# A change to a kernel

A Trainium2 kernel in raw Bass. Each change is traced through the code before it is run; then its result is given, and at the end why.

## The inputs

From the reference program:

~~~python
D_MODEL = 1024
BATCH = 1
SEQ = 1024
DEPTH = 1
DEC_BATCH = 8
DEC_SEQ = 4
PAST_LEN = 4096
PAGE_SIZE = 128
POOL_WINDOWS = (2, 4, 8, 16)
N_POOL_GROUPS = len(POOL_WINDOWS)
POOL_WIDTH = D_MODEL // 2
POOL_GROUP = POOL_WIDTH // N_POOL_GROUPS
POOL_HIST = max(POOL_WINDOWS) - 1
ATTN_GROUPS = ((128, 1), (512, 4), (2048, 16))
N_ATTN_GROUPS = len(ATTN_GROUPS)
HEAD_DIM = 64
HEADS_PER_GROUP = D_MODEL // 256
GROUP_WIDTH = HEADS_PER_GROUP * HEAD_DIM
ROPE_THETA = 10000.0
QB = 128
D_FF = 11 * D_MODEL // 4
CONV_W = 3
RMS_EPS = 1e-6
GATE_OFF = POOL_WIDTH + 3 * N_ATTN_GROUPS * GROUP_WIDTH
IN_WIDTH = GATE_OFF + 2 * D_MODEL
kernel_name = 'hybrid_pool_dilated_attn_convffn_step'
_drawn_inputs = setup_inputs
def setup_inputs(seed: int = 0) -> dict:
    key = jax.random.key(seed)
    ks = iter(jax.random.split(key, 32))
    def nrm(shape, scale):
        return scale * jax.random.normal(next(ks), shape, jnp.float32)
    wb = [min(w, PAST_LEN) for w, _ in ATTN_GROUPS]
    kvs = (DEPTH, DEC_BATCH)
    hd = (HEADS_PER_GROUP, HEAD_DIM)
    return {
        'x_prompt': nrm((BATCH, SEQ, D_MODEL), 1.0),
        'x_sample': nrm((DEC_BATCH, DEC_SEQ, D_MODEL), 1.0),
        'state_pool': nrm((DEPTH, DEC_BATCH, POOL_HIST, POOL_WIDTH), 1.0),
        'cache_k_w128': nrm(kvs + (wb[0],) + hd, 1.0),
        'cache_v_w128': nrm(kvs + (wb[0],) + hd, 1.0),
        'cache_k_w512': nrm(kvs + (wb[1],) + hd, 1.0),
        'cache_v_w512': nrm(kvs + (wb[1],) + hd, 1.0),
        'cache_k_w2048': nrm(kvs + (wb[2],) + hd, 1.0),
        'cache_v_w2048': nrm(kvs + (wb[2],) + hd, 1.0),
        'state_ffn_conv': nrm((DEPTH, DEC_BATCH, CONV_W - 1, 2 * D_FF), 1.0),
        'norm_mix_pre': 1.0 + nrm((DEPTH, D_MODEL), 0.05),
        'norm_mix_post': 1.0 + nrm((DEPTH, D_MODEL), 0.05),
        'norm_ffn_pre': 1.0 + nrm((DEPTH, D_MODEL), 0.05),
        'norm_ffn_post': 1.0 + nrm((DEPTH, D_MODEL), 0.05),
        'w_in': nrm((DEPTH, D_MODEL, IN_WIDTH), D_MODEL ** -0.5),
        'b_gate': nrm((DEPTH, 2 * D_MODEL), 0.1),
        'pool_w': nrm((DEPTH, N_POOL_GROUPS, POOL_GROUP, POOL_GROUP), POOL_GROUP ** -0.5),
        'pool_scale': 1.0 + nrm((DEPTH, POOL_WIDTH), 0.1),
        'w_branch_pool': nrm((DEPTH, POOL_WIDTH, D_MODEL), POOL_WIDTH ** -0.5),
        'w_branch_attn': nrm((DEPTH, GROUP_WIDTH, D_MODEL), GROUP_WIDTH ** -0.5),
        'w_out': nrm((DEPTH, D_MODEL, D_MODEL), D_MODEL ** -0.5),
        'ffn_w_up': nrm((DEPTH, D_MODEL, 2 * D_FF), D_MODEL ** -0.5),
        'ffn_conv_w': nrm((DEPTH, CONV_W, 2 * D_FF), CONV_W ** -0.5),
        'ffn_conv_b': nrm((DEPTH, 2 * D_FF), 0.02),
        'ffn_w_down': nrm((DEPTH, D_FF, D_MODEL), D_FF ** -0.5),
    }
def setup_inputs(seed=0):
    import zlib
    import numpy as np
    out = dict(_drawn_inputs(seed))
    spreads = {}
    factors = {'ffn_conv_b': 3.542}
    for name, (base, spread) in spreads.items():
        noise = np.random.default_rng([zlib.crc32(name.encode()), seed]).standard_normal(out[name].shape)
        drawn = base * np.exp(spread * noise) if base else spread * noise
        out[name] = __import__('jax').numpy.asarray(drawn.astype(out[name].dtype))
    for name, factor in factors.items():
        out[name] = (out[name] * factor).astype(out[name].dtype)
    return out
~~~

## The kernel

This version passes the check below. Parts that the changes do not touch are left out, as marked.

~~~python
from contextlib import ExitStack
import numpy as np
import concourse.bass as bass
from concourse import mybir
F32 = mybir.dt.float32
F32R = mybir.dt.float32r
ALU = mybir.AluOpType
ACT = mybir.ActivationFunctionType
AX_X = mybir.AxisListType.X
P = 128
D = 1024
KC = D // P
# ... lines 13 to 15 left out
T = TP + TS
# ... lines 17 to 19 left out
WINDOWS = ((128, 1), (512, 4), (2048, 16))
# ... lines 21 to 35 left out
HALF, BH, HK = T // 2, T // 4, KC // 2
# ... lines 37 to 52 left out
    both = np.concatenate([cos, -sin, sin], axis=1)
# ... lines 54 to 69 left out
def build(nc, io):
    ctx = ExitStack()
    with ctx:
# ... lines 73 to 150 left out
        Z = sb.end()
# ... lines 152 to 232 left out
        h2_hi, h2_f = at(Z)("h2_hi", [P, KC, T], F32R), at(Z)("h2_f", [P, KC, T])
# ... lines 234 to 240 left out
        t_lo = {1: h2_hi[:, 0:HK, HALF:T], 2: h2_lo[:, 0:HK, HALF:T], 3: h1_lo[:, 0:HK, :], 4: h1_lo[:, HK:KC, :]}
        RIGHT = {1: (h2_hi[:, 0:HK, 0:HALF], h2_lo[:, 0:HK, 0:HALF]), 2: (h2_hi[:, HK:KC, 0:HALF], h2_lo[:, HK:KC, 0:HALF]),
                 3: (h2_hi[:, HK:KC, HALF:T], h2_lo[:, HK:KC, HALF:T]), 4: (t_hi[4], t_lo[4]), 5: (t_hi[1], t_lo[1]),
# ... lines 244 to 270 left out
        RING = TW + 2 * 4 * KC * P
        wr_hi = [at(RING + 4 * KC * P * i)(f"wr_hi{i}", [P, HK, P], F32R) for i in range(4)]
# ... lines 273 to 289 left out
        PS = ctx.enter_context(nc.psum_tensor("PS", [P, 8, 512], F32))
# ... lines 291 to 304 left out
        caches = [(io[f"cache_k_w{w}"][0].rearrange("b w h d -> b w (h d)"),
                   io[f"cache_v_w{w}"][0].rearrange("b w h d -> b w (h d)")) for w, _ in WINDOWS]
        outs = {(n, g, s): io[f"{n}{WINDOWS[g][0]}_{s}"][0].rearrange("b w h d -> b w (h d)")
# ... lines 308 to 354 left out
        ht_done = [sem(f"ht_done{n}") for n in range(2)]
# ... lines 356 to 470 left out
        def _(sp):
# ... lines 472 to 510 left out
            def cached(which, g, b):
                _, dil = WINDOWS[g]
# ... lines 513 to 653 left out
            with sp.Fori(0, NB) as b:
                for a, name in ((0, "k"), (1, "v")):
                    load_up(b * 2 + (a + 1))
                    load_history(b * 2 + (a + 1))
                    for g, (w, _) in enumerate(WINDOWS):
# ... lines 659 to 715 left out
        def _(pool):
# ... lines 717 to 774 left out
            for g, (w, _) in enumerate(WINDOWS):
# ... lines 776 to 839 left out
        def _(pe):
# ... lines 841 to 846 left out
            def turn_tile(u, tiles, n, s, bank):
                pe.wait_ge(hn_ready[u], n + 1)
                pe.wait_ge(ht_done[u], n + 1)
# ... lines 850 to 858 left out
            def v_slot(g, n):
# ... lines 860 to 864 left out
                if g == 0:
                    pe.wait_ge(ht_done[0], n + 1 + 2)
# ... lines 867 to 916 left out
            def turn_probs(g, u):
# ... lines 918 to 921 left out
                for h in range(NH):
                    for _, blk in blocks_of(g, u):
# ... lines 924 to 927 left out
            def weigh_values(g, u):
# ... lines 929 to 935 left out
                for h in range(NH):
                    for _, blk in blocks:
# ... lines 938 to 1058 left out
                pe.transpose(PS[:, 6, NG * P:NG * P + DH], oT[:, :], ident[0:DH, 0:DH]).then_inc(s_turned, 1)
            def turn_sample():
                pe.wait_ge(s_rows_in, 16 * (NG * NH + 2 * NT * NH + 1))
                pe.wait_ge(c_lo, 4 + 1)
                for c in range(2):
                    last = pe.transpose(PS[:, 7, c * TS:(c + 1) * TS], sat[:, c * P:(c + 1) * P], ident[0:TS, 0:TS])
                last.then_inc(c_turned, 1)
            def branch(j, bank):
                if j == 0:
                    pe.wait_ge(ba_split, 2)
                    pe.wait_ge(c_lo, 5 + 1)
                    pe.wait_ge(sga_done, 1)
                elif j < KC - 1:
                    pe.wait_ge(ba_used, j)
                else:
                    pe.wait_ge(sga_done, KC)
                for k in range(2):
                    for n, (w, x) in enumerate(((ba_hi, attnT_hi), (ba_hi, attnT_lo), (ba_lo, attnT_hi))):
                        for b in range(NBLK):
                            last = pe.matmul(PS[:, bank + b, 0:BW], w[:, k, j * P:(j + 1) * P], x[:, k, b * BW:(b + 1) * BW],
                                             start=(k == 0 and n == 0), stop=(k == 1 and n == 2))
                last.then_inc(ba_done, 1)
            pe.wait_ge(merge_done, KC + 1)
            pe.wait_ge(p_nat, 1)
            channels(PAIR_GA, 0, KC, hT_hi, hT_lo, sig_done, KC + 1,
                     {1: turn_heads, 3: lambda: turn_attn(0), 6: lambda: turn_attn(1)})
            channels(PAIR_GA, 1, KC, hT_hi, hT_lo, merge_done, KC + 1,
                     {1: lambda: turn_attn(2), 4: lambda: turn_attn(3), 7: turn_sample})
            branch(0, 0)
            for j in range(2, KC):
                channels(PAIR_GA + j // 2, j % 2, KC, hT_hi, hT_lo, sga_done, j, first=3)
                branch(j - 1, 0)
            branch(KC - 1, 3)
            def out_tile(i):
                t0, rows = tile_of(ORDER[i])
                if i:
                    pe.wait_ge(mg_done, i + 2)
                pe.wait_ge(o_x2, i + 1)
                for k in range(KC):
                    if i == 0:
                        pe.wait_ge(wo_lo_done, k + 1)
                        pe.wait_ge(mg_done, 1 if k < KC - 2 else 2)
                    if i == 0 and k == 0:
                        pe.wait_ge(ba_used, KC - 1)
                    hi, lo = (mg_hi[i % 2] if i else mg_first)[:, k, 0:rows], mg_lo[:, k, t0:t0 + rows]
                    for j, (x, w) in enumerate(((hi, wo_hi), (hi, wo_lo), (lo, wo_hi))):
                        for b in range(2):
                            last = pe.matmul(PS[0:rows, 2 * (i % 2) + b, :], x, w[:, k, b * 512:(b + 1) * 512],
                                             start=(k == 0 and j == 0), stop=(k == KC - 1 and j == 2))
                last.then_inc(o_mm, 1)
            def turn_out(i):
                rows, bank = tile_of(ORDER[i])[1], 6 if i == 8 else 4 + 2 * (i % 2)
                pe.wait_ge(hn_ready[1], i + 1)
                pe.wait_ge(ht_done[1], i + 2 if i == 8 else i + 1)
                for c in range(KC):
                    last = pe.transpose(PS[:, bank + c // 4, (c % 4) * P:(c % 4) * P + rows],
                                        row[0:rows, c * P:(c + 1) * P], ident[0:rows, 0:rows])
                last.then_inc(ht_turned[1], 1)
            for i in range(NTILE):
                out_tile(i)
                if i:
                    turn_out(i - 1)
            def turn_tails(f):
                pe.wait_ge(ctail_done, f * 2 + 2)
                pe.wait_ge(cnat_done, f)
                for a in range(2):
                    last = pe.transpose(PS[0:2 + 2 * NB, 7, a * P:(a + 1) * P], ctail[a][:, :], ident[:, :])
                last.then_inc(ctail_t, 1)
            def turn_history(f):
                pe.wait_ge(chist_in, f * 16 + 16)
                pe.wait_ge(cedge, f)
                for a in range(2):
                    last = pe.transpose(PS[:, 6, a * P:(a + 1) * P], chist[:, a, :], ident[:, :])
                last.then_inc(chist_t, 1)
            def product(n, q, slot, bank, blocks=(0, 1)):
                hi, lo = RIGHT[n]
                pe.wait_ge(w_lo, q + (U0 + 1))
                for k in range(HK):
                    for j, (w, x) in enumerate(((wr_hi, hi), (wr_hi, lo), (wr_lo, hi))):
                        for b in blocks:
# ... lines 1139 to 1144 stand in the diff
                    pe.wait_ge(c_out, f * 7 + (U0 - 4))
                product(1, q, slot[0], 2).then_inc(p_done, 1)
                if first:
                    pe.wait_ge(o_step, 2 * NTILE)
                else:
# ... lines 1150 to 1161 stand in the diff
                    pe.wait_ge(t_lo_done, U0 + 3)
                    product(7, q + 3, slot[3], 2, (1,)).then_inc(p_done, 1)
                    pe.wait_ge(t_sums, TS0 + 8)
                else:
                    product(6, q + 2, slot[2], 4).then_inc(p_done, 1)
                    turn_history(f)
                    pe.wait_ge(u_out, f + (U0 + 1))
                    product(7, q + 3, slot[3], 2).then_inc(p_done, 1)
                pe.wait_ge(c_out, f * 7 + (U0 + 1))
                product(4, q + 4, slot[4], 0).then_inc(p_done, 1)
                if first:
                    pe.wait_ge(t_lo_done, U0 + 5)
                else:
                    turn_tails(f - 1)
                pe.wait_ge(c_out, f * 7 + (U0 + 2))
                product(5, q + 5, slot[5], 4).then_inc(p_done, 1)
                pe.wait_ge(c_out, f * 7 + (U0 + 4))
                product(3, q + 6, slot[6], 0).then_inc(p_done, 1)
            pe.wait_ge(ht_done[1], 7 + 2)
            up(0, 0, True)
            with pe.Fori(0, (FC - 2) // 4) as i:
                for r in range(1, 5):
                    up(i * 4 + r, r % 4)
            up(FC - 1, (FC - 1) % 4)
            pe.wait_ge(c_out, 7 * FC - 1 + U0)
            for G in range(3):
                tiles = [(3 * G + x, (3 * G + x) % 4, x * P) for x in range(3)]
                def part(f, n, pair, t0):
                    slot, rows = (G * FC + f) % NWD, tile_of(n)[1]
                    if n == 8:
                        passes = ((2 * TS, wd_hi), (TS, wd_lo))
                        for j, (both, w) in enumerate(passes if f < FC - 1 else passes[::-1]):
                            for b in range(2):
                                mm = pe.matmul(PS[0:both, 2 * pair + b, :], as_hi[slot][:, t0:t0 + both], w[slot][:, b * 512:(b + 1) * 512],
                                               start=(f == 0 and j == 0), stop=(f == FC - 1 and j == 1))
                        return mm
                    for j, (x, w) in enumerate(((as_hi, wd_hi), (as_hi, wd_lo), (as_lo, wd_hi))):
                        for b in range(2):
                            mm = pe.matmul(PS[0:rows, 2 * pair + b, :], x[slot][:, t0:t0 + rows], w[slot][:, b * 512:(b + 1) * 512],
                                           start=(f == 0 and j == 0), stop=(f == FC - 1 and j == 2))
                    return mm
                for f in range(FC - LATE):
                    pe.wait_ge(wd_lo_done, G * FC + f + 1)
                    for n, pair, t0 in [tiles[1], tiles[2], tiles[0]] if G == 0 else tiles:
                        if f == 0 and n == 0:
                            pe.wait_ge(c_out, 7 * FC + U0)
                        if f == 0 and n == 3:
                            pe.wait_ge(cnat_done, FC)
                        if f == 0 and n >= 4:
                            pe.wait_ge(f_free, n - 3)
                        mm = part(f, n, pair, t0)
                    mm.then_inc(wd_used, 1)
                    if G == 0 and f == 2:
                        turn_tails(FC - 1)
                late = [tiles[DOWN_ORDER[3 * G + x] - 3 * G] for x in range(3)]
                for x, (n, pair, t0) in enumerate(late):
                    for f in range(FC - LATE, FC):
                        pe.wait_ge(wd_lo_done, G * FC + f + 1)
                        mm = part(f, n, pair, t0)
                        if x == 2:
                            mm.then_inc(wd_used, 1)
                        elif f == FC - 1:
                            mm.then_inc(f_mm, 1)
        @block.scalar
        def _(act):
            def credit(s, n):
                act.nop().then_inc(s, n)
            credit(ss_done, 1)
            credit(sig_done, 1)
            def split_turned(u, n):
                t0, c0 = (TP, OWN) if n == 8 else (n * P, 0)
                bank = 2 + 2 * u + 2 * (n % 2)
                act.wait_ge(ht_turned[u], n + 1 + 2)
                act.activation(hT_hi[:, :, t0:t0 + P - c0],
                               PS[:, bank:bank + 2, :].rearrange("p b (c t) -> p (b c) t", t=P)[:, :, c0:P],
                               ACT.Copy).then_inc(ht_hi[u], 1)
                if n == 8:
                    for h in range(2):
                        act.activation(smp[h][:, :, 0:TS], PS[:, bank + h, :].rearrange("p (c t) -> p c t", t=P)[:, :, c0:P],
                                       ACT.Copy).then_inc(ht_hi[u], 1)
            act.dma_start(ident[:, :], io["c_ident"]).then_inc(ident_in, 16)
            act.dma_start(gb[:, :], io["norm_mix_pre"][0].partition_broadcast(P)).then_inc(gain_in, 16)
            act.wait_ge(pool_set, 1)
# ... lines 1245 to 1458 left out
            def out_turned(i):
# ... lines 1460 to 1464 left out
                if front:
                    act.activation(h1[:, :, t0:t0 + front], both[:, :, 0:front], ACT.Copy)
                    act.activation(h2_hi[:, 0:HK, t0:t0 + front], both[:, 0:HK, 0:front], ACT.Copy)
                act.activation(h2_hi[:, HK:KC, t0:t0 + rows], both[:, HK:KC, 0:rows], ACT.Copy).then_inc(ht_hi[1], 1)
            def split_weights(q, slot, src):
                if not isinstance(q, int) or q >= 4:
                    act.wait_ge(p_done, q + (U0 - 3))
                act.activation(wr_hi[slot][:, :, :], src, ACT.Copy).then_inc(w_hi, 1)
# ... lines 1473 to 1483 left out
            for i in range(NTILE):
# ... lines 1485 to 1489 left out
                if i == 8:
                    act.wait_ge(o_mm, 9 + 2)
                    summed(0, 0, 2, 2)
                    act.wait_ge(ht_done[1], 6 + 2)
# ... lines 1494 to 1506 left out
            act.wait_ge(ht_done[1], 9 + 2)
# ... lines 1508 to 1599 left out
        def _(dve):
            def credit(s, n):
                dve.nop().then_inc(s, n)
            credit(ht_done[0], 2)
            credit(ht_done[1], 2)
# ... lines 1605 to 1617 left out
            def low(u, n):
# ... lines 1619 to 1628 left out
                last.then_inc(ht_done[u], 1)
# ... lines 1630 to 1947 left out
            def out_turned(i):
# ... lines 1949 to 1955 left out
                if front == rows:
                    dve.tensor_tensor(h2_lo[:, :, t0:t0 + rows], both[:, :, 0:rows], h2_hi[:, :, t0:t0 + rows].bitcast(F32),
                                      ALU.subtract).then_inc(ht_done[1], 1)
                    return
                dve.tensor_tensor(t_sum[1][:, :, a:b], y12, h1[:, 0:HK, a:b], ALU.subtract).then_inc(t_step, 1)
                dve.tensor_tensor(h2_lo[:, HK:KC, t0:t0 + rows], both[:, HK:KC, 0:rows], h2_hi[:, HK:KC, t0:t0 + rows].bitcast(F32), ALU.subtract)
                if front:
                    dve.tensor_tensor(h2_lo[:, 0:HK, t0:t0 + front], both[:, 0:HK, 0:front], h2_hi[:, 0:HK, t0:t0 + front].bitcast(F32),
# ... lines 1964 to 1967 left out
                dve.nop().then_inc(ht_done[1], 1)
                steps[0] += 2
            def low_weights(q, slot, src):
                dve.wait_ge(w_hi, q + (U0 + 1))
                dve.tensor_tensor(wr_lo[slot][:, :, :], src, wr_hi[slot][:, :, :].bitcast(F32), ALU.subtract).then_inc(w_lo, 1)
# ... lines 1973 to 2151 left out
for _w, _ in WINDOWS:
# ... lines 2153 to 2155 left out
def kernel(**inputs):
# ... lines 2157 to 2165 left out
    return tuple(r.results[0][f"out_{name}"] for name, _ in _OUT)
~~~

## The check

Each version is built for the chip and then run in the instruction-level simulator with its race detector on. The run must end, and the outputs must be finite and agree with the reference within bounds. A version can fail by a data race, a semaphore race, a deadlock, NaN or inf, wrong values, a read of memory that it has not written, or a refusal by the build. The simulator fills memory that was never written with NaN and refuses most reads of bytes that still belong to an earlier tile. The race detector takes semaphore waits and drains, with what follows from them, as order. Queue order serves between TensorE's matmuls and transposes, except in the row-tile case below; on another engine it does not order a compute instruction's write after an earlier compute instruction's read, whatever the distance. It also counts as data races, when nothing orders them, two engines on one PSUM bank and 32-partition quadrant, reads included; two matmuls from different row tiles of one tiling mode into one bank and quadrant; and two Pool instructions in which different Q7 cores both read or both write the same 16 partitions, the cores being counted from each operand's start partition. A wait on an engine's compute instruction covers its earlier compute instructions. Most reads of SBUF or PSUM bytes last written under another tensor's name are refused, padding included.

## Change 1, to the kernel above

~~~diff
--- before.py
+++ after.py
@@ -1139,6 +1139,9 @@
                             last = pe.matmul(PS[:, bank + b, 0:BH], w[slot][:, k, :], x[:, k, b * BH:(b + 1) * BH],
                                              start=(k == 0 and j == 0), stop=(k == HK - 1 and j == 2))
                 return last
+            def keep_running(n):
+                for _ in range(n):
+                    pe.matmul(PS[:, 5, :], h2_hi[:, 0, 0:P], h2_hi[:, 0, 0:512], start=True, stop=True)
             def up(f, r, first=False):
                 q, slot = f * 7, [(7 * r + i) % 4 for i in range(7)]
                 if not first:
@@ -1150,12 +1153,16 @@
                     pe.wait_ge(c_out, f * 7 + U0)
                 product(2, q + 1, slot[1], 0).then_inc(p_done, 1)
                 if first:
+                    keep_running(5)
                     turn_out(8)
+                    keep_running(8)
                     pe.wait_ge(t_sums, TS0 + 4)
                     product(6, q + 2, slot[2], 4, (0,))
+                    keep_running(10)
                     pe.wait_ge(u_out, U0 + 1)
                     pe.wait_ge(t_lo_done, U0 + 1)
                     product(7, q + 3, slot[3], 2, (0,))
+                    keep_running(2)
                     pe.wait_ge(t_lo_done, U0 + 2)
                     product(6, q + 2, slot[2], 4, (1,)).then_inc(p_done, 1)
                     turn_history(f)
~~~

### Trace

1. Hunks in order.
- Hunk 1 adds `keep_running(n)`: n TensorE matmuls into `PS[:, 5, :]`, with stationary `h2_hi[:, 0, 0:P]`, moving `h2_hi[:, 0, 0:512]` and `start=True, stop=True`. It has no wait and no increment.
- Hunk 2 adds four calls under `if first:`: 5 before `turn_out(8)`, 8 after it, 10 after block 0 of product 6, and 2 after block 0 of product 7. That makes 25 matmuls, all on bank 5, with no semaphore touched.

2. Operand legality. `h2_hi` is `[P, KC, T]` in F32R, so both operands share one dtype, as `wr_hi` and `h2_hi` do in `product`. The stationary is 128 by 128 and the moving 128 by 512. The output is 512 fp32, or 2048 bytes, exactly one bank of `PS`, `[P, 8, 512]` F32. The Trainium skill's PSUM page allows at most 512 output columns in one bank per matmul. This closes.

3. Who writes `h2_hi[:, 0, 0:512]` before the first read? `act.activation(h2_hi[:, 0:HK, t0:t0 + front], ...)` writes chunk 0 of the front tokens. `product(1, q, slot[0], 2)` is ahead of every added matmul in the PE stream and reads `RIGHT[1]`, which is `h2_hi[:, 0:HK, 0:HALF]`. At b = 0 and 1 it covers columns 0 to 2*BH, where BH = T // 4 and HALF = T // 2. The reference gives T = 1024 + 32 = 1056, so BH = 264 and HALF = 528. Columns 0 to 511 of chunk 0 lie inside that read, under the same tensor name.

4. Could a write to those columns arrive between product 1 and the later fillers? `up` calls product 1 for every f, so `RIGHT[1]` must survive as an input to the last f. The overlay `t_lo[1]` is `h2_hi[:, 0:HK, HALF:T]`, starting at column 528, past 511. The aliases at `Z` do not alter this: a write as `h2_f` in these columns would spoil product 1 at f = 1. Reads beside other engines' reads of SBUF do not conflict.

5. Who last used bank 5? `turn_out(i)` takes bank `4 + 2 * (i % 2)` except at i = 8. Tiles 0, 2, 4 and 6 use banks 4 and 5; tiles 1, 3, 5 and 7 use 6 and 7; tile 8 uses 6 and 7. `out_tile` stays in banks 0 to 3. The last earlier contents of bank 5 are therefore tile 6.

6. Is tile 6 fully read before the first filler? The filler comes far earlier than block 1 of product 6, which waited for `t_lo_done` at U0 + 2, so this is the main suspicion. The stream has `pe.wait_ge(ht_done[1], 7 + 2)` just before `up(0, 0, True)`. `credit(ht_done[1], 2)` supplies 2 and each `out_turned` supplies one, on either path, so 9 means tiles 0 to 6. That count agrees with `turn_out(8)`, whose `i + 2` = 10 means tile 7, the last user of bank 6. On DVE the increment follows the subtracts from `both`; under the check a wait on an engine's compute instruction covers its earlier compute instructions, while the closing `nop` serves only behind a wait or a drain. ACT's reads are ahead of its `ht_hi[1]` increment, and DVE subtracts the `h2_hi` values that those activations made. The DVE wait for them is in lines left out, but the subtract needs it. Bank 5 is free at 9.

7. Does another engine touch bank 5 during the fillers? ACT's wait before `summed(0, 0, 2, 2)` is for `out_tile(8)`, whose matmuls are in banks 0 and 1. `turn_out(8)` and its readers stay in 6 and 7. Product 1 fills banks 2 and 3, product 2 fills 0 and 1, and block 0 of product 6 fills bank 4. The consumer of product 6 is told by its `p_done`, which only block 1 carries, after the last filler. No reader is released onto bank 5 early.

8. Does a filler destroy an open accumulation? Its `start=True` clears the written-bits of the whole bank, here only bank 5. Block 0 of product 6 is complete in bank 4 before the 10 fillers; block 0 of product 7 is complete in bank 2 before the 2. Block 1 of product 6 then starts bank 5 with `start=(k == 0 and j == 0)` and overwrites its 264 columns. Columns 264 to 511 keep filler data; later groups begin with their own `start`, and transposes overwrite.

9. TensorE neighbours. Fillers and products all contract over 128 partitions, one row tile, so queue order serves between them. Tile 6's transposes are ordered through `ht_done`.

10. Semaphores and progress. No count changes, and the fillers wait on nothing, so no cycle or early wait arises. Filler sums are finite products of written activations.

11. Forecast: the version passes. The riskiest new access is the first write to bank 5 after tile 6's readers, closed by `pe.wait_ge(ht_done[1], 7 + 2)`. The residual doubt is an unseen reader of bank 5 in the omitted lines.

Verdict before the run: it passes the check (chance of passing: 93 in 100).

### Result

The version passed the check. It also gave the right result on a Trainium2 chip.

## Why change 1 passed

A near version failed with a data race:

~~~text
PsumBankConflict: PSUM bank conflict (core 0): Activation READ(PS) and the earlier PE WRITE(PS) both use PSUM bank 7, partitions 0-31, and nothing orders them: the earlier instruction is PE instruction #4632 and engine Activation is only synchronized with PE instructions through #4624.
Prior Instruction I-6267 :  PE Matmult out=[dt.float32@PS_set+3584:[[4096, 128], [1, 512]]] in=[dt.float32r@h2_hi_190_set:[[8448, 128], [1, 512]], dt.float32r@wr_hi0_234_set:[[512, 128], [1, 128]]] start_tensor_calc=True stop_tensor_calc=True tile_size=(128, 128) tile_position=(0, 0) 
[cut]
~~~

From that version to this one:

~~~diff
--- before.py
+++ after.py
@@ -1142,5 +1142,5 @@
             def keep_running(n):
                 for _ in range(n):
-                    pe.matmul(PS[:, 7, :], wr_hi[0][:, 0, :], h2_hi[:, 0, 0:512], start=True, stop=True)
+                    pe.matmul(PS[:, 5, :], h2_hi[:, 0, 0:P], h2_hi[:, 0, 0:512], start=True, stop=True)
             def up(f, r, first=False):
                 q, slot = f * 7, [(7 * r + i) % 4 for i in range(7)]
@@ -1154,5 +1154,4 @@
                 product(2, q + 1, slot[1], 0).then_inc(p_done, 1)
                 if first:
-                    pe.wait_ge(ht_done[1], 8 + 2)
                     keep_running(5)
                     turn_out(8)
@@ -1168,5 +1167,4 @@
                     product(6, q + 2, slot[2], 4, (1,)).then_inc(p_done, 1)
                     turn_history(f)
-                    keep_running(4)
                     pe.wait_ge(t_lo_done, U0 + 3)
                     product(7, q + 3, slot[3], 2, (1,)).then_inc(p_done, 1)
~~~

The rule, from the check and the Trainium skill's PSUM page, is that two engines on one bank and quadrant need an order between them.

The easiest break was the first filler write to `PS[:, 5, :]`. `turn_out(6)` put its upper half in bank 5, and ACT and DVE read it. `pe.wait_ge(ht_done[1], 7 + 2)` stands before `up(0, 0, True)`. With `credit(ht_done[1], 2)` it requires seven completions, tiles 0 to 6, so the printed readers are done. `turn_out(7)` and `turn_out(8)` use banks 6 and 7, and bank 5's next consumer needs the `p_done` on block 1 of product 6, after the last filler there.

The near version wrote bank 7: 3584 = 7 × 512. Its `pe.wait_ge(ht_done[1], 8 + 2)` covered tile 7's readers only. `turn_out(8)` then placed new data in banks 6 and 7, and `keep_running(8)` overwrote bank 7 with nothing ordering it against ACT's read. ACT knows PE through #4624, and the write is #4632, eight later. That fits the last transpose followed by eight fillers. The pair is likely the eighth filler and `out_turned(8)`, since the message does not name the reader's line. Moving to bank 5 removes the conflict.

The trace in hindsight. Step 6 decided it: 9 − 2 = 7 completions, hence tiles 0 to 6. Steps 5 and 7 gave the bank map that keeps fillers away from tile 8. 

Step 6 rested partly on left-out lines: the DVE wait behind the `h2_hi` subtracts, and the lines before the closing `nop`. The skill's PSUM page says a `nop` increment is not a completion signal, and the check lets a wait on a compute instruction, not on a `nop`, cover earlier compute instructions. If tile 6 takes that path, the printed lines alone do not prove the order.

The pass settles the doubt about an unseen bank 5 reader for the checker. The chip run gave right results but does not prove that order.

To carry over. When filler matmuls are added to a PSUM bank, list each tile that the bank receives before and between the fillers, and find the wait that covers every reader of it. A wait ahead of a fresh transpose into the same bank does not cover that transpose's readers.
